# A change to a kernel

A Trainium2 kernel in Tile. Each change is traced through the code before it is run; then its result is given, and at the end why.

## The inputs

From the reference program:

~~~python
D_MODEL = 1024
BATCH = 1
SEQ = 512
DEPTH = 2
HEAD_DIM = 64
EPS = 1e-6
LRU_WIDTH = D_MODEL // 2
LRU_BLOCKS = 8
LRU_BLOCK = LRU_WIDTH // LRU_BLOCKS
LRU_CONV = 4
LRU_C = 8.0
SB_HEADS = 8
SB_WIDTH = SB_HEADS * HEAD_DIM
Q_BLOCK = 128
N_EVEN_SPLITS = 5
SWA_HEADS = D_MODEL // HEAD_DIM
SWA_KV_HEADS = 4
SWA_GROUP = SWA_HEADS // SWA_KV_HEADS
WINDOW = 128
D_FF = 2816
FFN_CONV = 3
N_EVEN = (DEPTH + 1) // 2
N_ODD = DEPTH // 2
N_MIXERS = 2
N_A = (DEPTH + 1) // 2
N_B = DEPTH // 2
N_SUB = 3
FFN_RES = 0.5
MLA_HEADS = 16
Q_LORA = 384
KV_LORA = 256
QK_NOPE = 64
QK_ROPE = 32
V_HEAD = 64
ROPE_THETA = 10000.0
DIL_GROUPS = ((128, 1), (512, 4), (2048, 16))
N_GROUPS = 3
DIL_HEADS = 16
DIL_HEAD_DIM = 64
DIL_BLOCK = 128
DIL_WIDTH = DIL_HEADS * DIL_HEAD_DIM
N_BUCKETS = 32
MAX_DISTANCE = 2048
_drawn_inputs = setup_inputs
def setup_inputs(seed=0):
    out = dict(first_inputs(seed))
    for name, value in second_inputs(seed + 1).items():
        if name != "x":
            out[name + "_2"] = value
    return out
def setup_inputs(seed=0):
    import zlib
    import numpy as np
    out = dict(_drawn_inputs(seed))
    spreads = {}
    factors = {'norm_mix_g': 8.0,
     'norm_ffn_g': 6.512,
     'ev_conv_b': 3.673,
     'ev_ba': 8.0,
     'ev_bx': 8.0,
     'ev_qn_g': 8.0,
     'ev_kn_g': 8.0,
     'od_qn_g': 8.0,
     'od_kn_g': 8.0,
     'od_sinks': 60.288,
     'ffn_conv_b': 8.0,
     'mla_q_norm_2': 64.0,
     'mla_kv_norm_2': 26.176,
     'norm_pre_2': 8.0,
     'norm_post_2': 8.0,
     'b_mod_2': 8.0,
     'ffn_w_gate_2': 3.416,
     'ffn_w_up_2': 3.176,
     'ffn_w_down_2': 3.186,
     'mla_w_in_2': 3.182,
     'mla_w_q_up_2': 3.504,
     'mla_w_kv_up_2': 3.199,
     'mla_w_o_2': 3.22,
     'dil_w_in_2': 3.238,
     'dil_w_o_2': 3.248,
     'rel_bias_2': 36.19}
    for name, (base, spread) in spreads.items():
        noise = np.random.default_rng([zlib.crc32(name.encode()), seed]).standard_normal(out[name].shape)
        drawn = base * np.exp(spread * noise) if base else spread * noise
        out[name] = __import__('jax').numpy.asarray(drawn.astype(out[name].dtype))
    for name, factor in factors.items():
        out[name] = (out[name] * factor).astype(out[name].dtype)
    return out
~~~

## The kernel

This version passes the check below. Parts that the changes do not touch are left out, as marked.

~~~python
from contextlib import ExitStack
import numpy as np
import concourse.bass as bass
import concourse.tile as tile
from concourse import mybir
F32 = mybir.dt.float32
F32R = mybir.dt.float32r
I32 = mybir.dt.int32
AF = mybir.ActivationFunctionType
ALU = mybir.AluOpType
PSUM = bass.MemoryType.PSUM
DRAM = bass.MemoryType.DRAM
SEQ, D, FF = 512, 1024, 2816
NB = D // 128
NFF = FF // 128
FF_PARTS = ((0, 6), (6, 4), (10, 6), (16, 6))
EPS = 1e-6
NEG = -1e30
ADA_LAG = 3
TWO_PARTS = (2,)
SPREAD = {0: (4, 6)}
END_AFTER = dict(ffn=(0, 1, 2, 4), mixer=(0, 1, 2, 4, 5))
HALVES = (slice(0, 256), slice(256, 512))
FULL = slice(0, 512)
SLOTS = dict(h=16, y=9, o=12, v=8, t=12)
BANKS = dict(A=3, B=2, C=2, D=1)
NRAW = 3
NHL = 4
F1 = ("ffn_w_gate", "ffn_w_up", "ffn_w_down")
F2 = ("ffn_w_gate_2", "ffn_w_up_2", "ffn_w_down_2")
WIDE = [(0, 4, 0, 256), (4, 4, 0, 256)]
HEAD_G = ("ev_qn_g", "ev_kn_g", "od_qn_g", "od_kn_g")
def tok_block(t):
    return lambda z: z[:, t * 128:(t + 1) * 128]
def tok_mod4(c):
    return lambda z: z.rearrange("p (m c) -> p c m", c=4)[:, c, :]
class Net:
    def __init__(self, ctx, tc, a):
        self.tc, self.nc, self.a = tc, tc.nc, a
        pool = lambda name, **k: ctx.enter_context(tc.tile_pool(name=name, bufs=1, **k))
        self.const, self.S, self.W, self.small = pool("const"), pool("s"), pool("w"), pool("small")
        self.psp = pool("psp", space=PSUM)
        self.dram = pool("dram", space=DRAM)
        self.queue, self.work = [], []
        self.n_dma = self.n_work = self.n_used = self.n_ring = 0
        self.raw, self.parts = {}, {}
        self.mod, self.gs, self.pg = {}, {}, {}
        self.flip = 0
        self.hold = True
        self.later_work = None
        self.last_silu = None
    def s(self, tag, name, dt=F32):
        return self.S.tile([128, 512], dt, tag=tag, name=name, bufs=SLOTS[tag])
    def s1(self, name, bufs, n=256):
        return self.S.tile([128, n], F32, tag=name, name=name, bufs=bufs)
    def tiny(self, tag, n, bufs=2, dt=F32):
        return self.small.tile([128, n], dt, tag=tag, name=tag, bufs=bufs)
    def ps(self, tag):
        return self.psp.tile([128, 512], F32, tag=tag, name="ps" + tag, bufs=BANKS[tag])
    def act(self, out, in_, func=AF.Copy, **k):
        return self.nc.scalar.activation(out=out, in_=in_, func=func, **k)
    def stt(self, out, in0, scalar, in1, op0=ALU.mult, op1=ALU.mult):
        self.nc.vector.scalar_tensor_tensor(out=out, in0=in0, scalar=scalar, in1=in1, op0=op0, op1=op1)
    def tt(self, out, in0, in1, op=ALU.mult, eng=None):
        (eng or self.nc.vector).tensor_tensor(out=out, in0=in0, in1=in1, op=op)
    def ts(self, out, in0, s1, s2=None, op0=ALU.mult, op1=None):
        k = {} if op1 is None else dict(op1=op1)
        self.nc.vector.tensor_scalar(out=out, in0=in0, scalar1=s1, scalar2=s2, op0=op0, **k)
    def copy(self, out, in_):
        self.nc.vector.tensor_copy(out=out, in_=in_)
    def mm(self, out, lhsT, rhs, start=True, stop=True, **k):
        self.nc.tensor.matmul(out=out, lhsT=lhsT, rhs=rhs, start=start, stop=stop, **k)
    def mm3(self, out, w, a, start, stop):
        self.mm(out, w[0], a[0], start, False)
        self.mm(out, w[0], a[1], False, False)
        self.mm(out, w[1], a[0], False, stop)
    def split(self, hi, lo, src):
        self.act(hi, src)
        self.tt(lo, src, hi, ALU.subtract)
    def hsplit(self, tag, src):
        hi, lo = self.s(tag, "hi", F32R), self.s(tag, "lo", F32R)
        self.split(hi, lo, src)
        return hi, lo
    def table(self, name, after=None):
        ins = self.nc.scalar.preload_act_table_set(name)
        self.after(ins, after)
        return ins
    def after(self, ins, prev):
        if prev is not None:
            self.tc.add_manual_dep(ins.ins, prev.ins.name, mybir.DependencyInfo(
                mybir.DependencyClass.NoSync, mybir.DependencyReason.DATA), reason="order")
    def plan_w(self, name, idx, k0, kt, c0, n, split=None, parts=None, use=True):
        ap = self.a[name]
        for i in idx:
            ap = ap[i]
        ap = ap.rearrange("(j p) n -> p j n", p=128)[:, k0:k0 + kt, c0:c0 + n]
        parts = parts or [(0, kt, c, 128) for c in range(0, n, 128)]
        self.queue.append(dict(ap=ap, kt=kt, n=n, split=split, parts=parts))
        i = len(self.queue) - 1
        if use:
            self.use(*[(i, p) for p in range(len(parts))])
        return i
    def use(self, *pieces):
        self.work += pieces
    def plan_vec(self, sub, vec):
        out = []
        src = self.ada_src[sub].rearrange("(j p) n -> p j n", p=128)
        for h in range(2):
            c0 = (self.ada_col[sub] + vec) * D + h * 512
            out += [dict(ap=src[:, 4 * m:4 * m + 4, c0:c0 + 512], kt=4, n=512, ada=(sub, vec, h, m)) for m in range(2)]
        return out
    def spread(self, ada, q0, w0, head, tail):
        pieces, chunks = self.work[w0:], self.queue[q0:]
        del self.work[w0:], self.queue[q0:]
        n, done, new = max(1, len(pieces) - tail - head), 0, {}
        for k, (i, p) in enumerate(pieces):
            if i not in new:
                new[i] = len(self.queue)
# ... lines 119 to 126 left out
    def _dma(self, i):
        c = self.queue[i]
        t = self.W.tile([128, 2048], F32, tag="raw", name="raw", bufs=NRAW)
        v = t[:, :c["kt"] * c["n"]].rearrange("p (k n) -> p k n", k=c["kt"])
        self.nc.sync.dma_start(out=v, in_=c["ap"])
        self.raw[i] = v
    def _piece(self, i, part):
        c = self.queue[i]
        raw = self.raw[i]
# ... lines 136 to 141 left out
        if self.in_ring(i, part):
            hi = self.W.tile([128, 1024], F32R, tag="whi", name="whi", bufs=NHL)
            lo = self.W.tile([128, 1024], F32R, tag="wlo", name="wlo", bufs=NHL)
        else:
            hi, lo = (self.s(t, "w", F32R) for t in c["parts"][part][4])
        if c["split"]:
            self.parts[i, part] = c["split"](raw, hi, lo, part)
            return
        k0, kt, c0, n = c["parts"][part][:4]
        h = hi[:, :kt * n].rearrange("p (k n) -> p k n", k=kt)
        l = lo[:, :kt * n].rearrange("p (k n) -> p k n", k=kt)
        r = raw[:, k0:k0 + kt, c0:c0 + n]
        self.split(h, l, r)
        self.parts[i, part] = (h, l)
    def in_ring(self, i, part):
        p = self.queue[i].get("parts")
        return part is not None and (self.queue[i]["split"] is not None or len(p[part]) == 4)
    def _ahead(self, n_hl=NHL):
        while self.n_work < len(self.work):
            i, part = self.work[self.n_work]
            ring = self.in_ring(i, part)
            slot = part is not None and not ring
            if ring and self.n_ring >= self.n_used + n_hl or part is not None and n_hl == 0 or slot and self.hold:
                break
            while self.n_dma < min(len(self.queue), i + NRAW):
                self._dma(self.n_dma)
                self.n_dma += 1
            self._piece(i, part)
            self.n_work += 1
            self.n_ring += ring
            self.ada_due()
    def piece(self):
        key = self.order.pop(0)
        self.n_used += self.in_ring(*key)
        self._ahead()
        return self.parts.pop(key)
    def start(self):
        self.order = [w for w in self.work if w[1] is not None]
        self._ahead(0)
    def _ada(self, raw, sub, vec, h, m):
        self.ada_due(m == 0)
# ... lines 183 to 192 left out
        if m:
            self.later_work = (self.n_work + ADA_LAG, lambda: self._ada_sum(acc, sub, vec, h))
    def ada_due(self, now=False):
        if self.later_work and (now or self.n_work >= self.later_work[0]):
            f, self.later_work = self.later_work[1], None
            f()
    def _ada_sum(self, acc, sub, vec, h):
        ps = self.ps("C")
        for g in range(4):
            self.mm(ps[32 * g:32 * g + 32, :128], self.ones[:, :32], acc[:, g * 128:(g + 1) * 128])
        row = self.small.tile([128, 128], F32, tag="adarow", name="adarow", bufs=1)
# ... lines 204 to 215 left out
        if vec == 1:
            self.scaled_gain(sub)
        if vec == 2 and sub >= 4:
            g = self.tiny("pg", 8, bufs=3)
            c0 = self.colbase["norm_post_2"] + (sub - 4) * 8
            self.stt(g, md[:, 16:24], 1.0 if (sub - 4) % 3 == 1 else 0.5, self.cols[:, c0:c0 + 8])
            self.pg[sub] = g
    def plan_first(self, sub):
        src = self.ada_src[sub].rearrange("(j p) n -> p j n", p=128)
        c0 = self.ada_col[sub] * D
        for k in range(NB):
            ap = src[:, k, c0:c0 + 2 * D].rearrange("p (g n) -> p g n", g=4)
            self.queue.append(dict(ap=ap, kt=4, n=512, first=(sub, k)))
            self.work.append((len(self.queue) - 1, None))
# ... lines 230 to 235 left out
        ps = self.first_ps
# ... lines 237 to 248 left out
        by = lambda t: t.rearrange("p (g i) -> p i g", g=4)
        self.tt(by(md[:, :16]), out.rearrange("p (i c) -> p i c", i=4)[:, :, :4], by(self.cols[:, b0:b0 + 16]), ALU.add)
        self.scaled_gain(sub)
    def scaled_gain(self, sub):
        g = self.gs[sub] = self.tiny("gs", 8, bufs=3)
        self.stt(g, self.mod[sub][:, 8:16], 1.0, self.norm_g(sub), ALU.add, ALU.mult)
    def norm_g(self, sub):
        if sub < 4:
            c0 = self.colbase["norm_ffn_g" if sub % 2 else "norm_mix_g"] + sub // 2 * 8
        else:
            c0 = self.colbase["norm_pre_2"] + (sub - 4) * 8
        return self.cols[:, c0:c0 + 8]
    def col(self, name, i=0):
        c = self.colbase[name] + i
        return self.cols[:, c:c + 1]
    def cload(self, tag, name, n=512):
        t = self.s(tag, name)
        self.nc.scalar.dma_start(out=t[:, :n], in_=self.a[name])
        return t
    def setup(self):
        nc, a, cn = self.nc, self.a, self.const
        self.ident = cn.tile([128, 128], F32, name="ident")
# ... lines 271 to 278 left out
        self.cols = cn.tile([128, n], F32, name="cols")
        stage = [self.s("t", "stage") for _ in range((n + 127) // 128)]
        for k, (name, r) in enumerate(vecs):
            t = a[name]
            if len(t.shape) == 2:
                t = t.rearrange("a b -> (a b)")
            elif len(t.shape) == 3:
                t = t.rearrange("a b c -> (a b c)")
            t = t.rearrange("(r p) -> r p", p=128)
# ... lines 288 to 299 left out
        for name in ("blk2", "rev"):
            t = cn.tile([128, 128], F32, name=name)
            nc.gpsimd.dma_start(out=t, in_=a["k_" + name])
            setattr(self, name, t)
        self.ones = cn.tile([128, 128], F32, name="ones")
# ... lines 305 to 307 left out
        silu = cn.tile([128, 16], F32, name="silu_c")
# ... lines 309 to 318 left out
    def columns(self, i):
        r = min(128, self.cols.shape[1] - 128 * i)
        ps = self.ps("C")
        self.nc.tensor.transpose(out=ps[:, :r], in_=self.stage[i][:r, :128], identity=self.ident[:r, :r])
        self.copy(self.cols[:, 128 * i:128 * i + r], ps[:, :r])
    def load_x(self):
        self.x = [self.const.tile([128, 512], F32, name=f"x{j}") for j in range(NB)]
        self.new_acc()
        for t in range(4):
# ... lines 328 to 331 left out
                ps = self.ps("A")
# ... lines 333 to 338 left out
                    if i % 2:
                        self.act(dst, src)
                    else:
                        self.copy(dst, src)
            if t % 2:
                for j in range(NB):
                    self.add_square(t // 2, self.x[j][:, HALVES[t // 2]])
    def store_x(self, half):
        for t in (2 * half, 2 * half + 1):
            for g in range(2):
                ps = self.ps("BC"[g])
                for i in range(4):
                    j = g * 4 + i
                    self.nc.tensor.transpose(out=ps[:, i * 128:(i + 1) * 128],
                                             in_=self.x[j][:, t * 128:(t + 1) * 128], identity=self.ident)
                o = self.s("t", "xout")
                if g:
                    self.act(o, ps)
                else:
                    self.copy(o, ps)
                self.nc.sync.dma_start(out=self.a["out"][0, t * 128:(t + 1) * 128, g * 512:(g + 1) * 512], in_=o)
    def new_acc(self):
        self.acc = [None, None]
    def add_square(self, half, src, bank=None):
        first = self.acc[half] is None
        if bank:
            sq = self.s1("sq", 3)
            self.act(sq, src, AF.Square)
            if first:
                self.acc[half] = self.ps(bank)
            self.sum_features(self.acc[half], sq, first)
        elif first:
            self.acc[half] = self.s1(f"acc{half}", 1)
            self.act(self.acc[half], src, AF.Square)
        else:
            sq = self.s1("sq", 3)
            self.act(sq, src, AF.Square)
            self.tt(self.acc[half], self.acc[half], sq, ALU.add)
    def sum_features(self, ps, sq, first):
        for t in range(2):
            sl = slice(t * 128, (t + 1) * 128)
            self.mm(ps[:, sl], sq[:, sl], self.ones, first and t == 0, True, skip_group_check=True)
    def rstd(self, acc, n=D):
        ps = acc
        if acc.shape[-1] == 256:
            ps = self.ps("C")
            self.sum_features(ps, acc, True)
        m, y, w = self.tiny("rm", 2), self.tiny("ry", 2), self.tiny("rw", 2)
        self.ts(m, ps[:, 0:256:128], 1.0 / n, EPS, ALU.mult, ALU.add)
        self.ts(y.bitcast(I32), m.bitcast(I32), 1, None, ALU.logical_shift_right)
        self.ts(y.bitcast(I32), y.bitcast(I32), -1, 0x5F3759DF, ALU.mult, ALU.add)
        for _ in range(3):
            self.stt(w, m, -0.5, y)
            self.tt(w, w, y)
            self.stt(y, w, 1.5, y, ALU.add, ALU.mult)
        for t in range(2):
            d = self.s1("diag", 2, 128)
            self.ts(d, self.ident, y[:, t:t + 1])
            self.mm(ps[:, 256 + t * 128:256 + (t + 1) * 128], self.ones, d, False, True, skip_group_check=True)
        return ps[:, 256:512]
    def modulate(self, sub, half, rb=None):
        if half == 0:
            self.h = ([self.s("h", f"hh{j}", F32R) for j in range(NB)], [self.s("h", f"hl{j}", F32R) for j in range(NB)])
        gs, md, sl = self.gs[sub], self.mod[sub], HALVES[half]
        rb = self.rstd(self.acc[half]) if rb is None else rb
        for j in range(NB):
            u = self.s1("u", 3)
            hh, hl = self.h[0][j][:, sl], self.h[1][j][:, sl]
            self.stt(u, self.x[j][:, sl], gs[:, j:j + 1], rb)
            self.act(hh, u, AF.Identity, bias=md[:, j:j + 1])
            self.stt(hl, u, md[:, j:j + 1], hh, ALU.add, ALU.subtract)
    def proj(self, out, w, acts, kts=range(NB), sl=FULL):
        for i, k in enumerate(kts):
            self.mm3(out[:, sl], (w[0][:, i, :], w[1][:, i, :]), (acts[0][k][:, sl], acts[1][k][:, sl]),
                     i == 0, i == len(kts) - 1)
    def proj_halves(self, outs, acts, kts=range(NB)):
        ws = [self.piece() for _ in outs]
        for sl in HALVES:
            for out, w in zip(outs, ws):
                self.proj(out, w, acts, kts, sl)
    def proj_next(self, tag, acts, kts=range(NB)):
        w = self.piece()
        ps = self.ps(tag)
        self.proj(ps, w, acts, kts)
        return ps
    def value_half(self, p, ws, acts, tb, tag, ptag):
        kts = [(k0 + i, w[0][:, i, :], w[1][:, i, :]) for k0, w in ws for i in range(w[0].shape[1])]
        ps = self.ps(ptag)
        for i in range(2):
            cut = tb(2 * p + i)
            o = ps[:, i * 256:(i + 1) * 256]
            for n, (k, wh, wl) in enumerate(kts):
                h, l = cut(acts[0][k]), cut(acts[1][k])
                self.mm(o, h, wh, n == 0, False)
                self.mm(o, h, wl, False, False)
                self.mm(o, l, wh, False, n == len(kts) - 1)
        v = self.s(tag, "v")
        self.act(v, ps)
        return [v[:, :256], v[:, 256:]]
    def values_from(self, ws, acts, tb=tok_block, tag="v", ptag="A"):
        return [v for p in range(2) for v in self.value_half(p, ws, acts, tb, tag, ptag)]
    def values(self, acts, tb=tok_block, tag="v", ptag="A"):
        w0 = self.piece()
        w1 = self.piece()
        return self.values_from([(0, w0), (4, w1)], acts, tb, tag, ptag)
    def pair_and_values(self, acts):
        outs = [self.ps("A"), self.ps("A")]
        w = [self.piece() for _ in range(4)]
        v = []
        for p, sl in enumerate(HALVES):
            for i in range(2):
                self.proj(outs[i], w[i], acts, sl=sl)
            v += self.value_half(p, [(0, w[2]), (4, w[3])], acts, tok_block, "v", "B")
        return outs, v
    def plan_out(self, name, idx, k0, kt):
        for c in range(4):
            self.plan_w(name, idx, k0, kt, c * 256, 256)
    def plan_last(self, name, idx, k0, kt):
        if kt == 4:
            for c in range(4):
                self.plan_w(name, idx, k0, 4, c * 256, 256, parts=WIDE[:1])
            return
        n, tags = 1024 // (kt - 4), ["vt"] * NB
        ring = lambda k: [self.plan_w(name, idx, k, kt - 4, c, n, parts=[(0, kt - 4, 0, n)]) for c in range(0, D, n)]
        if kt == NB:
            ring(k0)
            k0, tags = k0 + 4, ["tt"] * 4 + ["to"] * 4
        for c in range(4):
            self.plan_w(name, idx, k0, 4, c * 256, 256,
                        parts=[(0, 4, i * 128, 128, tags[2 * c + i]) for i in range(2)])
        if kt < NB:
            ring(k0 + 4)
    def plan_mixer_out(self, sub, name):
        if sub in TWO_PARTS:
            self.plan_out(name, (0,), 0, 4)
            self.plan_last(name, (0,), 4, 4)
        else:
            self.plan_last(name, (0,), 0, NB)
    def last_pieces(self, kt):
        out = [[] for _ in range(NB)]
        m = 2 if kt == 4 else 8 // (kt - 4)
        def ring(k0):
            for q in range(NB // m):
                w = self.piece()
                for i in range(m):
                    sl = slice(i * 128, (i + 1) * 128)
                    out[q * m + i].append((k0, (w[0][:, :, sl], w[1][:, :, sl])))
        if kt in (4, NB):
            ring(0)
        if kt > 4:
            for j in range(NB):
                out[j].append((4 if kt == NB else 0, self.piece()))
        if 4 < kt < NB:
            ring(4)
        return out
    def out_part(self, sub, acts, kts, mode, nxt=None):
        if mode in ("first", "mid"):
            for j in range(NB):
                ps = self.proj_next("A", acts, kts)
                self.finish_block(sub, j, ps, FULL, mode)
            return
        self.ada_due(True)
        self.new_acc()
        ws = self.last_pieces(len(kts))
        self.hold = True
        ends = [self.end_half(sub, half, nxt) for half in range(2)]
        for half in range(2):
            sl = HALVES[half]
            for j in range(NB):
                ps = self.ps("A")
                ks = [(k0 + i, w[0][:, i, :], w[1][:, i, :]) for k0, w in ws[j] for i in range(w[0].shape[1])]
                for n, (i, wh, wl) in enumerate(ks):
                    k = kts[i]
                    self.mm3(ps[:, sl], (wh, wl), (acts[0][k][:, sl], acts[1][k][:, sl]), n == 0, n == len(ks) - 1)
                self.finish_block(sub, j, ps, sl, mode)
                if half and j in END_AFTER["mixer" if mode == "only" else "ffn"]:
                    next(ends[0], None)
        for end in ends:
            for _ in end:
                pass
    def finish_block(self, sub, j, ps, sl, mode):
        last = mode in ("last", "only")
        if sub < 4:
            x = self.x[j][:, sl]
            self.stt(x, ps[:, sl], self.mod[sub][:, 16 + j:17 + j], x, ALU.mult, ALU.add)
            if last:
                self.add_square(sl.start // 256, x)
            return
        y = self.y[j][:, sl]
        if mode in ("first", "only"):
            self.act(y, ps[:, sl])
        else:
            self.tt(y, ps[:, sl], y, ALU.add)
        if last:
            self.add_square(sl.start // 256, y)
    def end_half(self, sub, half, nxt):
        sl = HALVES[half]
        if sub >= 4:
            rb = self.rstd(self.acc[half])
            self.acc[half] = None
            yield
            for j in range(NB):
                u = self.s1("u", 3)
                x = self.x[j][:, sl]
                self.stt(u, self.y[j][:, sl], self.pg[sub][:, j:j + 1], rb)
                self.tt(x, x, u, ALU.add, self.nc.gpsimd if j % 2 else None)
                if nxt is not None:
                    self.add_square(half, x, "C")
                if j == 3:
                    yield
            yield
        if nxt is None:
            self.store_x(half)
            return
        rb = self.rstd(self.acc[half])
        yield
        self.modulate(nxt, half, rb)
    def mixer_out(self, sub, o, nxt):
        if sub >= 4:
            self.y = [self.s("o", f"y{j}") for j in range(NB)]
        acts = ([], [])
        for k, t in enumerate(o):
            tags = "hh" if sub in TWO_PARTS and k < 4 else "vy"
            hi, lo = (self.s(tag, n, F32R) for tag, n in zip(tags, ("hi", "lo")))
            self.split(hi, lo, t)
            acts[0].append(hi)
            acts[1].append(lo)
        self.hold = False
        if sub in TWO_PARTS:
            self.out_part(sub, acts, range(4), "first")
            self.out_part(sub, acts, range(4, 8), "last", nxt=nxt)
        else:
            self.out_part(sub, acts, range(NB), "only", nxt=nxt)
    def plan_ffn(self, names, idx):
        for k0, kt in FF_PARTS:
            for c in range(k0, k0 + kt, 2):
                g = self.plan_w(names[0], idx, 0, NB, c * 128, 256, use=False)
                u = self.plan_w(names[1], idx, 0, NB, c * 128, 256, use=False)
                self.use((g, 0), (u, 0), (g, 1), (u, 1))
            (self.plan_last if k0 + kt == NFF else self.plan_out)(names[2], idx, k0, kt)
    def ffn(self, sub, nxt, conv=None):
        self.hold = False
        if sub >= 4:
            self.y = [self.s("y", f"y{j}") for j in range(NB)]
        for k0, kt in FF_PARTS:
            hid = ([], [])
            for b in range(k0, k0 + kt):
                if b == 0:
                    outs = [self.ps(t) for t in "ABAB"]
                    self.proj_halves(outs, self.h)
                if b < 2:
                    psg, psu = outs[2 * b:2 * b + 2]
                else:
                    psg, psu = self.proj_next("A", self.h), self.proj_next("B", self.h)
                s = self.s("t", "act")
                if conv is None:
                    self.last_silu = self.act(s, psg, AF.Silu)
                else:
                    cw = lambda t: self.col("ffn_conv_w", conv * 66 + t * NFF + b)
                    self.act(s, psg, AF.Identity, scale=cw(2), bias=self.col("ffn_conv_b", conv * NFF + b))
                    self.stt(s[:, 1:], psg[:, :511], cw(1), s[:, 1:], ALU.mult, ALU.add)
                    self.stt(s[:, 2:], psg[:, :510], cw(0), s[:, 2:], ALU.mult, ALU.add)
                    self.last_silu = self.act(s, s, AF.Silu)
                self.tt(s, s, psu)
                hi, lo = self.hsplit("o", s)
                hid[0].append(hi)
                hid[1].append(lo)
            self.out_part(sub, hid, range(kt), "first" if k0 == 0 else "last" if k0 + kt == NFF else "mid", nxt=nxt)
    def rsqrt(self, m, y, w, ss, n):
        self.ts(m, ss, 1.0 / n, EPS, ALU.mult, ALU.add)
        self.act(y, m, AF.Ln)
        self.act(y, y, AF.Exp, scale=-0.5)
        self.stt(w, m, -0.5, y)
        self.tt(w, w, y)
        self.stt(y, w, 1.5, y, ALU.add, ALU.mult)
    def head_rstd(self, ps):
        sq = self.s("t", "hsq")
        self.act(sq, ps, AF.Square)
        ss = self.ps("C")
        self.mm(ss, self.blk2, sq)
        m, y, w = self.s("t", "rsm"), self.s("t", "rsy"), self.s("t", "rsw")
        self.rsqrt(m, y, w, ss, 64)
        return y
    def kz_tiles(self, tag):
        out = []
        for e in range(2):
            t = self.s(tag, "kz")
            self.nc.gpsimd.memset(t[64 * (1 - e):64 * (1 - e) + 64, :], 0.0)
            out.append(t)
        return out
    def transpose4(self, blocks, perm=None, tag="t"):
        ps, t, n = self.ps("C"), self.s(tag, "pt"), 128 * len(blocks)
        for i, b in enumerate(blocks):
            self.nc.tensor.transpose(out=ps[:, i * 128:(i + 1) * 128], in_=b,
                                     identity=self.ident if perm is None else perm)
        self.flip ^= 1
        if self.flip:
            self.act(t[:, :n], ps[:, :n])
        else:
            self.copy(t[:, :n], ps[:, :n])
        return t
    def add_max(self, out, ps, bias, m):
        self.nc.vector.tensor_tensor_reduce(out=out, in0=ps, in1=bias, scale=1.0, scalar=-3e38, op0=ALU.add,
                                            op1=ALU.max, accum_out=m)
    def plan_even(self):
        w = lambda c, **k: self.plan_w("ev_w_in", (0,), 0, NB, c, 256, **k)
        for c in (0, 256):
            w(c)
        w(2048, parts=WIDE)
        for c in (512, 768):
            w(c)
        for c in range(2):
            if c:
                w(2304, parts=WIDE)
            q, k = w(1024 + 256 * c, use=False), w(1536 + 256 * c, use=False)
            self.use((q, 0), (k, 0), (q, 1), (k, 1))
        self.plan_mixer_out(0, "ev_w_out")
    def lru_rate(self):
        lam = self.cols[:, self.colbase["ev_lam"]:self.colbase["ev_lam"] + 4]
        e, t, s2, p = (self.tiny(f"lr{i}", 4, 1) for i in range(4))
        self.act(e, lam, AF.Abs)
        self.act(e, e, AF.Exp, scale=-1.0)
        self.ts(t, e, 2.0, None, ALU.add)
        self.nc.vector.reciprocal(out=t, in_=t)
        self.tt(t, t, e)
        self.tt(s2, t, t)
        self.nc.vector.memset(p, 1.0 / 19)
        for k in (17, 15, 13, 11, 9, 7, 5, 3, 1):
            self.tt(p, p, s2)
            self.ts(p, p, 1.0 / k, None, ALU.add)
        self.tt(p, p, t)
        self.ts(e, lam, -1.0, 0.0, ALU.mult, ALU.max)
        self.stt(p, p, 2.0, e, ALU.mult, ALU.add)
        self.ts(p, p, -8.0)
        return p
    def even(self, sub, nxt):
# ... lines 675 to 688 left out
        xc = []
        outs = [self.ps(t) for t in "AABB"]
        self.proj_halves(outs, self.h)
        cl = self.lru_rate()
        for b in range(4):
            ps = outs[b]
            cw = lambda t: self.col("ev_conv_w", t * 4 + b)
            x = self.s("o", "xc")
# ... lines 697 to 703 left out
                ps = self.ps("B")
# ... lines 705 to 732 left out
        for b in range(4):
            ps = self.proj_next("A", self.h)
            g = self.s("o", "gelu")
            ins = self.act(g, ps, AF.Gelu_apprx_tanh)
# ... lines 737 to 741 left out
        def q_keys():
            ps = self.proj_next("C", self.h)
            q = self.s("o", "q")
            self.stt(q, ps, g8, self.head_rstd(ps))
            return q
        def k_keys():
            ps = self.proj_next("C", self.h)
            y = self.head_rstd(ps)
            ks = self.kz_tiles("o")
            for e in range(2):
                sl = slice(64 * e, 64 * e + 64)
                self.stt(ks[e][sl], ps[sl], self.col("ev_kn_g")[sl], y[sl])
            return ks
        cur = (q_keys(), k_keys())
        for p in range(4):
# ... lines 757 to 763 left out
    def stick_logits(self, q, kz):
# ... lines 765 to 768 left out
        for e in range(2):
            for kb in (0, 1, 3, 2):
                i, c0, n = where[e][kb]
                self.mm(banks[i][:, c0:c0 + n], kz[e][:, kb * 128:(kb + 1) * 128], q[:, kb * 128:],
                        start=(kb in (0, 1)) or (kb == 2 and e == 0), skip_group_check=True)
        one = (lambda u: u[:, :128]), [[1, 128]]
        ends = (lambda u: u.rearrange("p (b c) -> p b c", c=128)[:, 0:4:3, :]), [[0, 2], [1, 128]]
        both = (lambda u: u.rearrange("p (e f c) -> p e f c", e=2, f=2)[:, :, 0, :]), [[0, 2], [1, 128]]
        diag = (one, ends, one, ends, both)
        sp = []
        for z, (sel, pat) in zip(banks, diag):
            t = self.s("o", "sp")
            self.act(t, z, AF.Abs)
# ... lines 782 to 788 left out
    def stick_out(self, p, z, v):
        banks, where, diag, sp = z
        for e in range(2):
            for kb in range(4):
                i, c0, n = where[e][kb]
                self.mm(banks[i][:, c0:c0 + n], self.ntri, sp[i][:, c0:c0 + n], start=False, skip_group_check=True)
                for k2 in range(kb + 1, 4):
                    i2, d0, m = where[e][k2]
                    o = c0 + (k2 - kb) * 128
                    self.mm(banks[i][:, o:o + m], self.nones, sp[i2][:, d0:d0 + m], start=False,
                            skip_group_check=True)
        wt = []
        for z, (sel, pat) in zip(banks, diag):
            t = self.s("t", "w")
            zd = sel(z)
# ... lines 804 to 817 left out
    def window_scores(self, q, kz, bias, rq=None, sink=None, stats=None):
        m, sm, nm = self.tiny("wm", 8, 3), self.tiny("wsum", 8, 3), self.tiny("wnm", 8, 3)
        by = lambda t: t.rearrange("p (n e) -> p n e", e=2)
        st = []
        def cuts(n):
            k0 = 0 if n else 128
            return [(slice(e * 256 + k0, (e + 1) * 256), slice(2 * n + e, 2 * n + e + 1)) for e in range(2)]
        def exps(n):
            for sl, i in cuts(n):
                self.act(st[n][:, sl], st[n][:, sl], AF.Exp, bias=nm[:, i], scale=1.0 if rq is None else rq[:, i],
                         accum_out=sm[:, i])
        for n in range(4):
            ps, s = self.ps("B"), self.s("t", "sc")
            k0 = 0 if n else 128
            for e in range(2):
                self.mm(ps[:, e * 256 + k0:(e + 1) * 256], q[:, n * 128:(n + 1) * 128],
                        kz[e][:, (n - 1) * 128 + k0:(n + 1) * 128])
            for e, (sl, i) in enumerate(cuts(n)):
                self.add_max(s[:, sl], ps[:, sl], bias(e)[:, k0:], m[:, i])
            st.append(s)
            c = slice(2 * n, 2 * n + 2)
            if n % 2 and rq is not None:
                c = slice(2 * n - 2, 2 * n + 2)
                self.tt(m[:, c], m[:, c], rq[:, c])
# ... lines 842 to 859 left out
    def window_out(self, st, v, v0, perm=None):
        po = self.ps("D")
        for n in range(4):
            parts = (0, 1) if n else (1,)
            bl = [(e, pr) for pr in parts for e in range(2)]
            pt = self.transpose4([st[n][:, e * 256 + pr * 128:e * 256 + pr * 128 + 128] for e, pr in bl], perm)
            for i, (e, pr) in enumerate(bl):
                self.mm(po[64 * e:64 * e + 64, n * 128:(n + 1) * 128], v[n - 1 + pr][:, v0[e]:v0[e] + 64],
                        pt[:, i * 128:(i + 1) * 128], start=pr == parts[0], stop=pr == 1)
        return po
    def plan_odd(self):
        for c in (1024, 1280, 0, 256, 512, 768):
            self.plan_w("od_w_in", (0,), 0, NB, c, 256, parts=WIDE if c == 1280 else None)
        self.plan_mixer_out(2, "od_w_out")
    def odd(self, sub, nxt):
# ... lines 875 to 880 left out
        self.table("natural_log_exp_and_others", self.last_silu)
        outs, v = self.pair_and_values(self.h)
        kz = []
        for ps in outs:
            kn = self.s("t", "kn")
            self.stt(kn, ps, self.col("od_kn_g"), self.head_rstd(ps))
            for g in range(2):
                ks = self.kz_tiles("o")
                for e in range(2):
                    src, dst = kn[64 * g:64 * g + 64], ks[e][64 * e:64 * e + 64]
                    if e == g:
                        self.copy(dst, src)
                    else:
                        nc.gpsimd.dma_start(out=dst, in_=src)
                kz.append(ks)
        def query():
            ps = self.proj_next("A", self.h)
            q, sq, ss = self.s("o", "q"), self.s("t", "hsq"), self.ps("C")
            self.act(sq, ps, AF.Square)
            self.act(q, ps, scale=g8)
            for n in range(4):
                self.mm(ss[:, n * 128:(n + 1) * 128], sq[:, n * 128:(n + 1) * 128], self.blk2)
            m, y, w = (self.tiny(n, 8, 3) for n in ("qm", "qy", "qw"))
            self.rsqrt(m, y, w, ss[:, ::64], 64)
            return q, y
# ... lines 906 to 919 left out
    def plan_mla(self):
        for c, n in ((0, 256), (256, 256), (512, 160)):
            self.plan_w("mla_w_in_2", (0,), 0, NB, c, n, parts=[(0, 8, 0, 128), (0, 8, n - 128, 128)])
        for qd in range(4):
            kv = self.plan_w("mla_w_kv_up_2", (0,), 0, 2, qd * 512, 512, split=self.split_kv_up, parts=[0, 1])
            q = self.plan_w("mla_w_q_up_2", (0,), 0, 3, qd * 384, 384, split=self.split_q_up, parts=[0, 1], use=False)
            self.use((q, 0), (q, 1))
        self.plan_mixer_out(5, "mla_w_o_2")
    def split_q_up(self, raw, hi, lo, part):
        rv = raw.rearrange("p k (h c) -> p k h c", h=4)
        hv = hi[:, :768].rearrange("p (k n) -> p k n", k=3)
        lv = lo[:, :768].rearrange("p (k n) -> p k n", k=3)
        for e, moves in ((0, ((0, 0, 96), (80, 96, 16), (64, 112, 16))),
                         (1, ((64, 0, 32), (80, 32, 16), (64, 48, 16), (0, 64, 64)))):
            for src, dst, n in moves:
                c = 128 * e + dst
                self.split(hv[:, :, c:c + n], lv[:, :, c:c + n], rv[:, :, 2 * part + e, src:src + n])
        return hv, lv
    def split_kv_up(self, raw, hi, lo, part):
        hv, lv = hi[:, :512], lo[:, :512]
        v4 = lambda t: t.rearrange("p (k h c) -> p k h c", k=2, h=4)
        self.split(v4(hv), v4(lv), raw.rearrange("p k (h t c) -> p k t h c", h=4, t=2)[:, :, part])
        return hv.rearrange("p (k n) -> p k n", k=2), lv.rearrange("p (k n) -> p k n", k=2)
    def latent_norm(self, lat, gain, n):
        acc = [None, None]
        for half in range(2):
            self.new_acc()
            for t in lat:
                self.add_square(half, t[:, HALVES[half]])
            acc[half] = self.acc[half]
        out = ([], [])
        for _ in lat:
            out[0].append(self.s("o", "lath", F32R))
            out[1].append(self.s("o", "latl", F32R))
        for half in range(2):
            sl = HALVES[half]
            rb = self.rstd(acc[half], n)
            for i, t in enumerate(lat):
                u = self.s1("u", 3)
                self.stt(u, t[:, sl], self.col(gain, i), rb)
                self.split(out[0][i][:, sl], out[1][i][:, sl], u)
        return out
    def mla(self, sub, nxt):
        tabs = [self.cload("v", "k_cse"), self.cload("v", "k_cso")]
        mask = self.cload("o", "k_causal")
        lat = []
        outs = [self.ps(t) for t in "AABB"]
        self.proj_halves(outs, self.h)
        for i in range(6):
            ps = outs[i] if i < 4 else self.proj_next("A", self.h)
            t = self.s("t", "lat")
            self.act(t, ps)
# ... lines 972 to 977 left out
        psa, psb = self.ps("B"), self.ps("B")
# ... lines 979 to 986 left out
        def keys_values(qd):
            w = self.piece()
            kf = []
            for pr in range(2):
                ps = self.ps("A")
                self.proj(ps, cut(w, 128 * pr), ckv, range(2))
                for e in range(2):
# ... lines 994 to 997 left out
                    kf.append(t)
            kv[qd] = (kf, self.values_from([(0, self.piece())], ckv))
        def queries():
            w = self.piece()
            out = []
            for e in range(2):
                ps = self.ps("A")
                self.proj(ps, cut(w, 128 * e), cq, range(3))
                t = self.s("h", "q")
                self.tt(t, ps, tabs[e])
                out.append(t)
            return out
# ... lines 1010 to 1042 left out
                ps, s, w, c = self.ps("B"), st[e][n], 128 * (n + 1), slice(4 * e + n, 4 * e + n + 1)
# ... lines 1044 to 1050 left out
    def causal_transposed(self, st):
        blk = lambda n, kb: st[n][:, kb * 128:(kb + 1) * 128]
        ta = self.transpose4([blk(n, 0) for n in range(4)], tag="h")
        tb = self.transpose4([blk(1, 1), blk(2, 1), blk(3, 1), blk(3, 3)], tag="h")
        tc = self.transpose4([blk(2, 2), blk(3, 2)], tag="h")
        return {0: (ta, 0), 1: (tb, 0), 3: (tb, 384), 2: (tc, 0)}
    def plan_dil(self):
        w = lambda g, t, c, n, **k: self.plan_w("dil_w_in_2", (0,), 0, NB, g * 3072 + t * 1024 + c, n, **k)
        for qd in range(4):
            q, k = w(0, 0, qd * 256, 256, use=False), w(0, 1, qd * 256, 256, use=False)
            self.use((q, 0), (k, 0))
            w(0, 2, qd * 256, 256, parts=WIDE)
            self.use((q, 1), (k, 1))
        for qd in range(4):
            for g in (1, 2):
                w(g, 2, qd * 256, 256, parts=WIDE)
            for i in range(2):
                for g in (1, 2):
# ... lines 1069 to 1071 left out
    def dil_bias(self):
# ... lines 1073 to 1077 left out
        self.bias_dram = self.dram.tile([48, 1024], F32, name="biasvec")
# ... lines 1079 to 1085 left out
    def bias_tile(self, g, h, out):
        ap = self.bias_dram
        off = (16 * g + h) * 1024 + (0, 384, 640)[g]
        self.nc.scalar.dma_start(out=out, in_=bass.AP(ap.tensor, ap.offset + off, [[1, 128], [1, out.shape[-1]]]))
    def dil_query(self, ps, g, tag):
        t = self.s(tag, "q")
        src = ps.rearrange("p (m c) -> p c m", c=4) if g else ps.rearrange("p (n i) -> p n i", i=128)
        self.act(t.rearrange("p (n i) -> p n i", i=128)[:, :, ::-1], src, scale=0.125)
        return t
    def dil_keys(self, ps, g, tag):
        ks = self.kz_tiles(tag)
        for e in range(2):
            sl = slice(64 * e, 64 * e + 64)
            dst, src = ks[e][sl], ps[sl]
            if g:
                dst, src = dst.rearrange("p (c m) -> p c m", c=4), src.rearrange("p (m c) -> p c m", c=4)
            if e:
                self.act(dst, src)
            else:
                self.copy(dst, src)
        return ks
    def dilated(self, sub, nxt):
        st0 = self.tiny("st0", 128, 1)
        st0v = st0.rearrange("p (n t h) -> p n t h", n=4, t=2)
        v, qk, bias = {}, {}, {}
        def load0(j):
            bias[j] = self.s("v", "bias0")
            for e in range(2):
                self.bias_tile(0, 2 * j + e, bias[j][:, e * 256:(e + 1) * 256])
        def project0(j):
            if j == 0:
                outs, v[0] = self.pair_and_values(self.h)
                self.dil_bias()
                load0(0)
            else:
                outs = [self.proj_next("A", self.h), self.proj_next("A", self.h)]
            if j + 1 < NB:
                load0(j + 1)
            qk[j] = self.dil_query(outs[0], 0, "o"), self.dil_keys(outs[1], 0, "o")
            if j % 2 == 0 and j:
                v[j // 2] = self.values(self.h)
        u0, st = [], {}
# ... lines 1128 to 1142 left out
        def project12(j):
            if j % 2 == 0:
                v[j // 2] = [self.values(self.h, tok_mod4) for _ in range(2)]
            out = []
            for g in (1, 2):
                q = self.dil_query(self.proj_next("A", self.h), g, "o")
                out.append((q, self.dil_keys(self.proj_next("A", self.h), g, "o")))
            qk[j] = out
        project12(0)
        ps = self.ps("C")
# ... lines 1153 to 1184 left out
                ps, s = self.ps("B"), self.s("t", "sc")
# ... lines 1186 to 1223 left out
        by = lambda t: t.rearrange("p (c m) -> p c m", c=4)
# ... lines 1225 to 1236 left out
def body(tc, a, subs=range(10)):
    subs = list(subs)
    with ExitStack() as ctx:
# ... lines 1240 to 1248 left out
        n.modulate(subs[0], 0, rb[0])
        n._ahead()
        n.modulate(subs[0], 1, rb[1])
        if not subs[0]:
            for i in range(1, len(n.stage)):
                n.columns(i)
        for i, sub in enumerate(subs):
            run(n, sub, subs[i + 1] if i + 1 < len(subs) else None)
def plan(n, subs):
# ... lines 1258 to 1264 left out
    done = {subs[0]}
    for i, sub in enumerate(subs):
        q0, w0 = len(n.queue), len(n.work)
        if sub == 0:
            n.plan_even()
        elif sub == 2:
            n.plan_odd()
        elif sub == 5:
            n.plan_mla()
        elif sub == 8:
            n.plan_dil()
        elif sub < 4:
            n.plan_ffn(F1, (sub // 2,))
        else:
            n.plan_ffn(F2, ((sub - 4) // 3, 0 if (sub - 4) % 3 == 0 else 1))
        for nxt in subs[i + 1:i + (3 if sub not in (0, 2, 5) else 2)]:
            if nxt not in done and (nxt == subs[i + 1] or subs[i + 1] in (2, 5)):
                extra = extra + [c for v in (0, 1, 2) for c in n.plan_vec(nxt, v)]
                done.add(nxt)
        n.spread(extra, q0, w0, *SPREAD.get(sub, (6, 10)))
        extra = []
def run(n, sub, nxt):
    if sub == 0:
        n.even(sub, nxt)
    elif sub == 2:
        n.odd(sub, nxt)
    elif sub == 5:
        n.mla(sub, nxt)
    elif sub == 8:
        n.dilated(sub, nxt)
    else:
        n.ffn(sub, nxt, conv=sub // 2 if sub < 4 else None)
def buckets(dist):
    f = np.float32
    d = np.maximum(dist, 1).astype(f)
    large = 16 + (np.log(d / f(16)) / f(np.log(2048 / 16)) * f(16)).astype(np.int32)
    return np.where(dist < 16, dist, np.minimum(large, 31))
def constants():
# ... lines 1303 to 1323 left out
    k["k_c4"] = np.tile(c2, (4, 1)).astype(f)
    k["k_s4"] = np.tile(s2, (4, 1)).astype(f)
# ... lines 1326 to 1343 left out
def kernel(**inputs):
    import concourse.bacc as bacc
    from concourse.bass_utils import run_bass_kernel_spmd
    nc = bacc.Bacc("TRN2", target_bir_lowering=False, num_devices=1)
    arrays, aps = {}, {}
    for name, value in {**inputs, **constants()}.items():
        v = np.ascontiguousarray(value)
        arrays[f"in_{name}_dram"] = v
        aps[name] = nc.dram_tensor(f"in_{name}_dram", v.shape, mybir.dt.from_np(v.dtype), kind="ExternalInput").ap()
    aps["out"] = nc.dram_tensor("out_0_dram", (1, SEQ, D), F32, kind="ExternalOutput").ap()
# ... lines 1354 to 1358 left out
~~~

## The check

Each version is built for the chip and then run in the instruction-level simulator with its race detector on. The run must end, and the outputs must be finite and agree with the reference within bounds. A version can fail by a data race, a semaphore race, a deadlock, NaN or inf, wrong values, a read of memory that it has not written, or a refusal by the build. The simulator fills memory that was never written with NaN and refuses most reads of bytes that still belong to an earlier tile. Tile gives a tile its slot at its first write; tiles of one tag take their slots in the order in which the code first writes them, while other ready work may be reordered; a deadlock over slots is found when the kernel is built. The race detector takes semaphore waits and drains, with what follows from them, as order. Queue order serves between TensorE's matmuls and transposes, except in the row-tile case below; on another engine it does not order a compute instruction's write after an earlier compute instruction's read, whatever the distance. It also counts as data races, when nothing orders them, two engines on one PSUM bank and 32-partition quadrant, reads included; two matmuls from different row tiles of one tiling mode into one bank and quadrant; and two Pool instructions in which different Q7 cores both read or both write the same 16 partitions, the cores being counted from each operand's start partition. A wait on an engine's compute instruction covers its earlier compute instructions. Most reads of SBUF or PSUM bytes last written under another tensor's name are refused, padding included.

## Change 1, to the kernel above

~~~diff
--- before.py
+++ after.py
@@ -17,6 +17,7 @@
 EPS = 1e-6
 NEG = -1e30
 ADA_LAG = 3
+FIFTH_AFTER = 3
 TWO_PARTS = (2,)
 SPREAD = {0: (4, 6)}
 END_AFTER = dict(ffn=(0, 1, 2, 4), mixer=(0, 1, 2, 4, 5))
@@ -28,6 +29,7 @@
 NHL = 4
 F1 = ("ffn_w_gate", "ffn_w_up", "ffn_w_down")
 F2 = ("ffn_w_gate_2", "ffn_w_up_2", "ffn_w_down_2")
+FIFTH = [(0, 4, 0, 128, "tt"), (4, 4, 0, 128, "tt"), (0, NB, 128, 128)]
 WIDE = [(0, 4, 0, 256), (4, 4, 0, 256)]
 HEAD_G = ("ev_qn_g", "ev_kn_g", "od_qn_g", "od_kn_g")
 def tok_block(t):
@@ -416,6 +418,14 @@
         for sl in HALVES:
             for out, w in zip(outs, ws):
                 self.proj(out, w, acts, kts, sl)
+    def proj_halves5(self, outs, acts):
+        ws = [[(0, self.piece())] for _ in range(4)]
+        ws.append([(0, self.piece()), (4, self.piece())])
+        for sl in HALVES:
+            for out, pieces in zip(outs, ws):
+                ks = [(k0 + i, w[0][:, i, :], w[1][:, i, :]) for k0, w in pieces for i in range(w[0].shape[1])]
+                for n, (k, wh, wl) in enumerate(ks):
+                    self.mm3(out[:, sl], (wh, wl), (acts[0][k][:, sl], acts[1][k][:, sl]), n == 0, n == NB - 1)
     def proj_next(self, tag, acts, kts=range(NB)):
         w = self.piece()
         ps = self.ps(tag)
@@ -513,6 +523,9 @@
                 self.finish_block(sub, j, ps, sl, mode)
                 if half and j in END_AFTER["mixer" if mode == "only" else "ffn"]:
                     next(ends[0], None)
+                if half and j == FIFTH_AFTER:
+                    self.hold = False
+                    self._ahead()
         for end in ends:
             for _ in end:
                 pass
@@ -572,9 +585,13 @@
     def plan_ffn(self, names, idx):
         for k0, kt in FF_PARTS:
             for c in range(k0, k0 + kt, 2):
-                g = self.plan_w(names[0], idx, 0, NB, c * 128, 256, use=False)
+                parts = FIFTH if c == 2 else None
+                g = self.plan_w(names[0], idx, 0, NB, c * 128, 256, parts=parts, use=False)
                 u = self.plan_w(names[1], idx, 0, NB, c * 128, 256, use=False)
-                self.use((g, 0), (u, 0), (g, 1), (u, 1))
+                if c == 2:
+                    self.use((g, 0), (g, 1), (u, 0), (g, 2), (u, 1))
+                else:
+                    self.use((g, 0), (u, 0), (g, 1), (u, 1))
             (self.plan_last if k0 + kt == NFF else self.plan_out)(names[2], idx, k0, kt)
     def ffn(self, sub, nxt, conv=None):
         self.hold = False
@@ -584,10 +601,12 @@
             hid = ([], [])
             for b in range(k0, k0 + kt):
                 if b == 0:
-                    outs = [self.ps(t) for t in "ABAB"]
-                    self.proj_halves(outs, self.h)
+                    outs = [self.ps(t) for t in "ABABA"]
+                    self.proj_halves5(outs, self.h)
                 if b < 2:
                     psg, psu = outs[2 * b:2 * b + 2]
+                elif b == 2:
+                    psg, psu = outs[4], self.proj_next("B", self.h)
                 else:
                     psg, psu = self.proj_next("A", self.h), self.proj_next("B", self.h)
                 s = self.s("t", "act")
~~~

### Trace

1. Hunks in order.
- `FIFTH_AFTER = 3` is a new constant.
- `FIFTH` is a three-part list. Two `"tt"` parts take two `t` tiles each, and the third is an ordinary ring part.
- `proj_halves5` takes six pieces and drives five PSUM tiles.
- `out_part` sets `self.hold = False` and calls `_ahead()` at `half == 1, j == 3`.
- `plan_ffn` gives the gate chunk with `c == 2` the `FIFTH` parts and a new order of use.
- `ffn` takes banks "ABABA", and `b == 2` uses `outs[4]` plus one `proj_next("B")`.

2. Does the piece order match the consumers? Planned: (g0,0), (u0,0), (g0,1), (u0,1), (g2,0), (g2,1), (u2,0), (g2,2), (u2,1).
- `proj_halves5` pops four, then two. `b == 2` pops (u2,0), and `b == 3` pops (g2,2) and (u2,1).
- Parts 0 and 1 hold columns 0 to 127 with k 0..3 and 4..7. Part 2 holds columns 128 to 255 with all 8 k.
- `c == 2` occurs only in the first entry of `FF_PARTS`, (0, 6). The order agrees.

3. Are the shapes and start flags right? A `tt` tile is 128x512 F32R, and `hi[:, :4*128]` fills exactly 512.
- The ks list for out 4 has 4 + 4 = 8 entries. `n == 0` starts it and `n == NB - 1` stops it.
- For outs 0..3, k runs 0..7 from one piece.
- The second half's start matmul clears the written bits of its bank, but the first half's columns are already complete and only bits are cleared. The data stays, as the Trainium skill's PSUM page states.

4. Are there enough banks? A has 3 and B has 2, so "ABABA" takes all five.
- The third B tile (`b == 2`) waits for `outs[1]`, which `self.tt(s, s, psu)` of b = 0 reads last.
- The fourth A tile (`b == 3`) waits for `outs[0]`, read in b = 0.
- Neither wait points forward, so the banks turn over.

5. When do the FIFTH pieces get their `t` slots? `_ahead` breaks on `slot and self.hold`, but the ring limit `self.n_ring >= self.n_used + n_hl` applies only to ring pieces.
- In a mixer's `last_pieces(8)` hold is False. Once four ring pieces are used, the four ring pieces of the next ffn are split, and then (g2,0) and (g2,1) at once.
- The out weights there are tags "tt" x4 and "to" x4, which is 8 + 4 = 12 `t` tiles, all of `SLOTS["t"]`. FIFTH's four `t` tiles become numbers 13 to 16 and wait for the oldest.
- The oldest are freed by half 1's matmuls, which need `acts`, weights already split, and A banks. With `nxt` not None, `end_half` uses `u`, `sq`, `diag`, `tiny`, C banks and `h`, and no `t`.
- Other ready work may pass the waiting split, so this wait resolves. After an ffn (kt = 6, tags "vt" x8), 8 + 4 = 12 fits.

6. Do the raw tiles still turn over? NRAW is 3. Gate chunk g stays until (g2,2), which needs ring tile 6, whose slot comes from ring tile 2, freed by `proj_halves5`. The up chunk takes a second slot, and a third remains for an ada chunk. The placement of ada chunks is in left-out lines of `spread`, so nothing is claimed from it.

7. What does the new `self.hold = False` reach? The printed writers of `hold` are:
- `__init__`: True.
- `mixer_out`: False, after `acts` are split.
- `ffn` start: False.
- `out_part` after `last_pieces`: True.

The True in `out_part` keeps slot pieces back through a following mixer, until its `mixer_out`. The new line cancels it in the same `out_part`, whatever `nxt` is. Parts of `even`, `odd`, `mla` and `dilated` are left out, but the diff touches none of them.

8. Which mixers follow such an `out_part`? Walking the subs in order:
- Sub 0 is entered with hold True from `__init__`, so it is safe.
- Sub 1 (ffn) leaves hold False for sub 2. Sub 2 is in `TWO_PARTS`: `plan_out` gives ring pieces, and `plan_last` with kt == 4 gives `WIDE[:1]` parts of length 4, also ring. There are no slot pieces, so nothing is taken early.
- Sub 4 leaves hold False for sub 5 (mla), and sub 7 leaves it False for sub 8 (dilated). Both plan `plan_last(name, (0,), 0, NB)`.

9. The queue tail of sub 8, by hand. With kt == NB, n = 1024 // 4 = 256, so `ring(k0)` plans exactly 4 ring pieces. Then come 8 slot pieces with tags tt, tt, tt, tt, to, to, to, to.
- Let the mixer's last projection piece be popped, with U ring pieces used. All earlier ones are used, so `n_ring` may rise to U + 4.
- Those four are the out projection's ring pieces.
- The next item has `slot` True. With hold False the break condition is false, because `ring` is False and n_hl is 4.
- `_piece` therefore runs `self.s(t, "w", F32R)` for all eight: 12 `t` tiles and 4 `o` tiles.
- With the old hold True, `_ahead` stopped at the first of them.

10. Is any `t` tile still needed in the mixer after that pop? `project12(j)` pops the query and key pieces of pair j, and the last pair's pieces are the last projections.
- The scores of that pair need `qk[j]`, so they come after it in the code. The printed line `ps, s = self.ps("B"), self.s("t", "sc")` takes `t` tiles for scores. `transpose4` also defaults to tag `t`.
- These are first written after the twelve weight tiles in code order, so they wait for a weight tile.

11. Can a weight tile be released before then? Its readers are the matmuls in `out_part`, whose moving operands are `acts`. Those are split from the list `o` of attention outputs, which needs the last pair's softmax and hence those score tiles.
- Score tile waits for weight tile, weight tile waits for the out projection, and the out projection waits for the score. This is a closed cycle over 12 of 12 slots.
- Reordering of ready work does not help, since writes within one tag keep code order and nothing later frees a `t` slot.

12. Does sub 5 close the cycle first? At the last `queries()` pop the same 12 `t` tiles are taken. Which tag `st` uses in mla is in left-out lines, so it may already stick there. Sub 8 does not depend on that.

13. Could the new `_ahead()` call harm anything itself? At j == 3 it usually finds the ring full. Before a mixer it breaks at once on a ring piece, and before an ffn the FIFTH pieces were already emitted. The damage comes from the flag left False.

14. Weighing. The new banks, flags and piece order hold up. The slot cycle in the mixers with eight-block out projections does not depend on timing and is found when the kernel is built, ahead of any value or race. The forecast is a deadlock over the `t` slots, in sub 8 at the latest.

Verdict before the run: it deadlocks (chance of passing: 5 in 100).

### Result

The version deadlocked.

~~~text
DeadlockException: Deadlock detected!
Tile psB_15779 (needed by I-15780, InstMatmult from kernel.py::74) is waiting for a slot of tag 'B' of pool 'psp' (bufs=2); all of that tag's slots are held by psB_15765, psB_15772.
Tile psA_16077 (needed by I-16078, InstMatmult from kernel.py::74) is waiting for a slot of tag 'A' of pool 'psp' (bufs=3); all of that tag's slots are held by psA_15991, psA_16019, psA_16048.
Tile sc_15763 (needed by I-15767, InstCustomDveAnt from kernel.py::660) is waiting for a slot of tag 't' of pool 's' (bufs=12); all of that tag's slots are held by w_15649, w_15650, w_15653, w_15654, w_15659, w_15660, w_15663, w_15664, w_15669, w_15673, w_15679, w_15683.
Tile hi_15953 (needed by I-15955, InstActivation from kernel.py::63) is waiting for a slot of tag 'v' of pool 's' (bufs=8); all of that tag's slots are held by hi_15929, hi_15933, hi_15937, hi_15941, hi_15945, hi_15949, v_15482, v_15497.
Tile whi_15963 (needed by I-15965, InstActivation from kernel.py::63) is waiting for a slot of tag 'whi' (without tag= or offset=, a tile's tag is its name) of pool 'w' (bufs=4); all of that tag's slots are held by whi_15433, whi_15465, whi_15501, whi_15643.
Tile raw_15967 (needed by I-15968, InstDMACopy from kernel.py::133) is waiting for a slot of tag 'raw' (without tag= or offset=, a tile's tag is its name) of pool 'w' (bufs=3); all of that tag's slots are held by raw_15667, raw_15677, raw_15961.
If the tiles on a line above must be live at the same time, raise bufs= for their tag or give some of them another tag.
  line 1373, in kernel: with tile.TileContext(nc) as tc:
~~~

## Why change 1 failed

Another version passed the same check. Against the failing version:

~~~diff
--- before.py
+++ after.py
@@ -526,6 +526,7 @@
                 if half and j == FIFTH_AFTER:
                     self.hold = False
                     self._ahead()
+                    self.hold = True
         for end in ends:
             for _ in end:
                 pass
~~~

The added `self.hold = False` at `j == FIFTH_AFTER` is not undone before the next `out_part`, so it cancels the `self.hold = True` that `out_part` sets after `last_pieces`. In the passing kernel that flag kept slot pieces back through the following mixer until `mixer_out`.

With it False, `_ahead` passes `slot and self.hold`. Once the last projection piece is popped, it splits the last of the four ring pieces of the output projection and then its eight slot pieces. Tags "tt" four times and "to" four times take 8 + 4 = 12 `t` tiles, which are the twelve `w_…` tiles in the message.

`sc_15763`, an `add_max` output, comes later and needs a `t` slot. The weights are freed only by the output matmuls. Those need `acts`, the last of them split from the attention output that needs the scores. The cycle closes, and the lines for tags B, A, v, whi and raw are its backlog.

The mixer is likely mla. `v_15482` and `v_15497` are 15 apart, which fits one activation, one PSUM tile, 12 matmuls (2 cuts, 2 k, 3 products) and the next tile. Eight k would need 48 matmuls.

The repair, hunk 1, sets the flag back to True after `_ahead()`, so the window closes again. That cures the cycle. The deciding rule is the one given under The check: tiles of one tag are first written, and so get their slots, in code order.

On a chip. The build stops while the instructions are being ordered, so no program exists and nothing reaches a chip.

The trace in hindsight. Steps 7, 9 and 11 decided it: the flag stays False, eight slot pieces fill 12 of 12 `t` tiles, and the scores wait behind them. The message shows exactly those twelve tiles and the waiting `sc_15763`. Step 12 left open whether sub 5 sticks first. The tile numbers answer that it likely does, so sub 8, on which steps 10 and 11 were worked partly from left-out lines, was only the fallback. The passing version keeps FIFTH's early `t` tiles, the "ABABA" banks and the new piece order, which settles the doubts of steps 2 to 6 as far as the check goes, the ada placement of step 6 included.

To carry over. When a change clears a flag that holds back prefetch into shared slots, follow the flag to its next writer and count, for every phase between, the tiles the prefetch may take against the tag's `bufs`.
